# A change to a kernel

A Trainium2 kernel in raw Bass. Each change is traced through the code before it is run; then its result is given, and at the end why.

## The inputs

From the reference program:

~~~python
D_MODEL = 1024
BATCH = 1
SEQ = 512
DEPTH = 2
N_MIXERS = 2
N_A_LAYERS = (DEPTH + 1) // 2
N_B_LAYERS = DEPTH // 2
DIL_CONFIGS = ((128, 1), (512, 4), (2048, 16))
N_GROUPS = len(DIL_CONFIGS)
A_HEADS = 8
A_HEAD_DIM = 128
A_WIDTH = A_HEADS * A_HEAD_DIM
A_QKV_COLS = 3 * N_GROUPS * A_WIDTH
B_HEADS = 8
Q_LORA = 256
KV_LORA = 128
NOPE_DIM = 128
ROPE_DIM = 64
V_DIM = 128
QK_DIM = NOPE_DIM + ROPE_DIM
B_IN_COLS = Q_LORA + KV_LORA + ROPE_DIM
D_FF = 4 * D_MODEL
ROPE_THETA = 10000.0
EPS = 1e-6
Q_BLOCK = 128
NEG_FILL = -1e30
POOL_WINDOWS = (2, 4, 8, 16)
N_POOL_GROUPS = 4
POOL_GROUP_DIM = D_MODEL // 16
POOL_WIDTH = N_POOL_GROUPS * POOL_GROUP_DIM
HEAD_DIM = 64
N_Q_HEADS = D_MODEL // 128
N_KV_HEADS = 2
GROUP = N_Q_HEADS // N_KV_HEADS
Q_WIDTH = N_Q_HEADS * HEAD_DIM
KV_WIDTH = N_KV_HEADS * HEAD_DIM
WINDOW = 128
ROT_DIM = HEAD_DIM // 4
ROPE_THETA_2 = 500000.0
CONV_WIDTH = D_MODEL // 4
CONV_K = 3
N_BRANCHES = 3
FFN_K = 3
ALPHA = (2 * DEPTH) ** 0.25
def setup_inputs(seed=0):
    out = dict(first_inputs(seed))
    for name, value in second_inputs(seed + 1).items():
        if name != "x":
            out[name + "_2"] = value
    return out
def setup_inputs(seed=0):
    import zlib
    import numpy as np
    out = dict(_drawn_inputs(seed))
    spreads = {}
    factors = {'a_q_gain': 6.308,
     'a_k_gain': 5.762,
     'b_q_a_gain': 8.0,
     'b_kv_a_gain': 2.864,
     'b_q_gain': 8.0,
     'b_k_gain': 8.0,
     'pool_scale_2': 2.824,
     'attn_sinks_2': 59.568}
    for name, (base, spread) in spreads.items():
        noise = np.random.default_rng([zlib.crc32(name.encode()), seed]).standard_normal(out[name].shape)
        drawn = base * np.exp(spread * noise) if base else spread * noise
        out[name] = __import__('jax').numpy.asarray(drawn.astype(out[name].dtype))
    for name, factor in factors.items():
        out[name] = (out[name] * factor).astype(out[name].dtype)
    return out
~~~

## The kernel

This version passes the check below. Parts that the changes do not touch are left out, as marked.

~~~python
from contextlib import ExitStack, contextmanager
import numpy as np
import concourse.bass as bass
from concourse import mybir
F32 = mybir.dt.float32
F32R = mybir.dt.float32r
BF16 = mybir.dt.bfloat16
I32 = mybir.dt.int32
ALU = mybir.AluOpType
ACT = mybir.ActivationFunctionType
AX_X = mybir.AxisListType.X
P = 128
S = 512
# ... lines 14 to 59 left out
HALVES = (slice(0, 256), slice(256, 512))
HALF_TURN = [i + 8 if i < 8 else i - 8 if i < 16 else i for i in range(32)]
# ... lines 62 to 129 left out
def block_program(nc, n_slabs, x_in, weights, consts, tables, masks_a, swaps_a, gains, table_h, layer_in, posn, out):
    with ExitStack() as ctx:
# ... lines 132 to 136 left out
        HH = sb("HH", [P, KT, S], F32R)
        HL = sb("HL", [P, KT, S], F32R)
# ... lines 139 to 149 left out
        arena = sb("arena", [P, 44 * S + 256])
# ... lines 151 to 153 left out
        def tiles(at, n=1):
            return arena[:, at * S:(at + n) * S]
        def tiles3(at, n):
            return tiles(at, n).rearrange("p (n s) -> p n s", s=S)
# ... lines 158 to 161 left out
        tab = tiles3(0, 4)
# ... lines 163 to 165 left out
        sq = tiles3(7, NSQ)
        sq_hi, sq_lo = MH[:, 6:8, :], ML[:, 6:8, :]
        rs = tiles3(11, 4)
        rsn = tiles(13)
        sq_first = tiles3(18, 8)
        sq_late = (tiles(8), tiles(9), tiles(10), tiles(14))
        xg, t1, t2 = tiles(15), tiles(16), tiles(17)
        hf = tiles3(15, NHF)
        rs_first = tiles(36)
        warm = tiles(36)
        relu = tiles3(18, 2)
        prob = tuple(tiles(18 + n) for n in range(6)) + tuple(
            arena[:, 42 * S + 256 + n * S:42 * S + 256 + (n + 1) * S] for n in range(2))
        pT = tiles3(16, 2)
        own = col[:, 0:32]
        st_both, st_other, st_least, st_gap, st_exp, st_weight = (
            xg[:, a:b] for a, b in ((0, 128), (128, 160), (160, 176), (176, 208), (208, 240), (240, 256)))
        qk = tiles3(24, 12)
        vA = tiles(36, 4).rearrange("p (t s) -> p t s", s=512)
        vB = arena[:, 40 * S:42 * S + 256].rearrange("p (t s) -> p t s", s=256)
        lat = tiles3(24, 4)
        msq = tiles3(28, 4)
        kR = tiles(32)
        kg, kt1, kt2 = tiles(18), tiles(19), tiles(20)
        m_in = tuple(tiles3(at, 5) for at in (33, 24))
        q_hi, k_hi = (tuple(tuple(tiles_r(at + n, 1) for n in range(first, first + 2)) for at in (33, 24)) for first in (0, 3))
        q_lo = (tuple(tiles_r(38 + n, 1) for n in range(2)), (HH[:, 5, :], HH[:, 6, :]))
        k_lo = (tuple(tiles_r(n, 1) for n in range(2)), (HH[:, 7, :], HL[:, 7, :]))
        m_sq = tiles3(4, 5)
        kr_hi, kr_lo = HH[:, 3, :], HH[:, 4, :]
        qr2 = (HL[:, 3:5, :], HL[:, 5:7, :])
        vM2 = tuple(tiles(at, 2).rearrange("p (t s) -> p t s", s=256) for at in (40, 9))
        rs_k = (tiles3(13, 2), tiles3(23, 20)[:, 0:20:19, :])
        smM, pTM = tuple(tiles(18 + n) for n in range(3)), tiles3(21, 2)
        XS = tiles3(26, 8)
        XS4 = XS.rearrange("p (n k) s -> p n k s", k=2)
        SH = tiles_r(34, 6).rearrange("p (m n t) -> p m n t", m=3, n=4)
        SL = tiles_r(5, 6).rearrange("p (m n t) -> p m n t", m=3, n=4)
        x_sum = [tiles(at, 2).rearrange("p (n t) -> p n t", n=4) for at in (40, 5, 7, 9)]
        t_raw = tiles(13, 4).rearrange("p (m j c) -> p m j c", m=4, j=2)
        t_hi, t_lo = (tuple(tiles_r(at + 8 * n, 4).rearrange("p (m j c) -> p m j c", m=4, j=2)
                            for n in range(2)) for at in (18, 22))
        tw_ffn, tw_up = (tiles(at, 3).rearrange("p (n t) -> p n t", t=256) for at in (40, 9))
        tw_out, up_out = tiles3(40, 2), tiles3(9, 2)
        hf2 = tiles3(11, 2)
        cosH, sinH = tiles(0), tiles(1)
        invc = tiles3(2, 2)
        mask_h = arena[:, 4 * S:4 * S + 256]
        posf = tiles(22)
        ang, red = sinH, cosH
        UP = 16 + S
        u = arena[:, 5 * S:5 * S + 2 * UP].rearrange("p (n s) -> p n s", s=UP)
        wsum = arena[:, 8 * S:8 * S + 2 * UP].rearrange("p (n s) -> p n s", s=UP)
        pooled = tiles3(11, 2)
        mg = tiles3(5, 8)
        ycv = tiles3(5, 8)
        hfH = tiles3(13, NHF)
        xc, gb = tiles3(16, 2), tiles3(18, 2)
        sg = tiles3(16, 4)
        silu = tiles3(15, 2)
        gc, cy = tiles3(20, 2), tiles3(22, 2)
        up_y, up_silu, up_hf = tiles3(5, 2), tiles(7), tiles(8)
        up_raw = [tiles(at, 2).rearrange("p (n t) -> p n t", t=S) for at in (26, 28, 30, 32)]
        rest = arena_r[:, 12 * S:18 * S].rearrange("p (n t) -> p n t", t=S)[:, 0:6:5, :]
        up_sums = [(MH[:, 6:8, :], ML[:, 6:8, :])] + [
            tuple(tiles_r(at, 2).rearrange("p (n t) -> p n t", t=S) for at in pair) for pair in ((34, 36), (38, 40))] + [
            (tiles_r(42, 2).rearrange("p (n t) -> p n t", t=S), rest)]
        XT4 = XT[:, :, :].rearrange("p (n k) s -> p n k s", k=2)
        gx_raw = [tiles(at, 2).rearrange("p (n t) -> p n t", t=256) for at in (24, 26, 28, 30)]
        gx = [(HH[:, 0:KT:2, 256:S], HL[:, 0:KT:2, 256:S])] + [
            tuple(tiles_r(at, 2).rearrange("p (n t) -> p n t", t=256) for at in pair)
            for pair in ((32, 34), (36, 38), (40, 42))]
        g_raw = [tiles(at, 2).rearrange("p (m c) -> p m c", c=256) for at in (20, 22)]
        g_hi, g_lo = ([tiles_r(at, 2).rearrange("p (m c) -> p m c", c=256) for at in pair] for pair in ((28, 24), (30, 26)))
        c_raw = [tiles(at, 2).rearrange("p (m c) -> p m c", c=256) for at in (5, 7)]
        c_hi, c_lo = ([tiles_r(at, 2).rearrange("p (m c) -> p m c", c=256) for at in pair] for pair in ((36, 42), (38, 13)))
        gy_raw = [tiles(at, 2).rearrange("p (n t) -> p n t", t=256) for at in (13, 18, 20, 22)]
        gy = [tuple(x[:, 2 * m:2 * m + 2, :].rearrange("p a (b t) -> p (a b) t", t=256) for x in (MH, ML)) for m in range(4)]
        tw_conv = [tiles(at, 3).rearrange("p (n t) -> p n t", t=256) for at in (18, 20)]
        tw_gate, gate_out = tiles(13, 3).rearrange("p (n t) -> p n t", t=256), tiles3(13, 2)
        CP = 2 + S
        cx = arena[:, 24 * S:24 * S + 2 * CP].rearrange("p (n s) -> p n s", s=CP)
        qh = tiles3(27, 5)
        kzH = tiles3(32, 2)
        vzH = tiles(34, 2).rearrange("p (h t s) -> p h t s", h=2, s=P)
        vtH = tiles(36)
        smH = tiles3(36, 3)
        out_raw = tiles(41)
        smH3 = tuple(tiles(36 + n) for n in range(3))
        pTH = tiles3(39, 2)
# ... lines 256 to 261 stand in the diff
        const_load, gain_load, out_done = sem("const_load"), sem("gain_load"), sem("out_done")
        q_first, warm_ready = sem("q_first"), sem("warm_ready")
        table_load, mask_load = sem("table_load"), sem("mask_load")
        table_h_load, layer_load = sem("table_h_load"), sem("layer_load")
        w_load = [sem(f"w_load{i}") for i in range(SLOTS)]
        w_hi, w_used = sem("w_hi"), sem("w_used")
        w_lo = [sem(f"w_lo{i}") for i in range(SLOTS)]
        w_first = sem("w_first")
        acc_free = [sem("acc_free0"), sem("acc_free1")]
        split_src, split_hi, split_done = sem("split_src"), sem("split_hi"), sem("split_done")
        sq_ready, sq_used = sem("sq_ready"), sem("sq_used")
        sq_low, qk_kept, ones_ready = sem("sq_low"), sem("qk_kept"), sem("ones_ready")
        ts_ready = sem("ts_ready")
        pre_ready = sem("pre_ready")
        rs_ready, qk_done = sem("rs_ready"), sem("qk_done")
        att_s, att_m, att_e, att_n = sem("att_s"), sem("att_m"), sem("att_e"), sem("att_n")
        ap_s, ap_m, ap_e, ap_x, ap_g, ap_w = (sem(f"ap_{n}") for n in "smexgw")
        ap_n, ap_t, ap_c, ap_v, ap_o, ap_h = (sem(f"ap_{n}") for n in "ntcvoh")
        att_t, att_c, att_o, att_h = sem("att_t"), sem("att_c"), sem("att_o"), sem("att_h")
        lat_taken = sem("lat_taken")
        mp_gained, mp_copied, mp_rope = sem("mp_gained"), sem("mp_copied"), sem("mp_rope")
        mp_turned, kr_gained, kr_turned = sem("mp_turned"), sem("kr_gained"), sem("kr_turned")
        lat_sq, lat_sum, lat_rs = sem("lat_sq"), sem("lat_sum"), sem("lat_rs")
        mp_proj, mp_sq, mp_added, mp_sum = sem("mp_proj"), sem("mp_sq"), sem("mp_added"), sem("mp_sum")
        mp_rs, mp_done, mp_v, mp_free, mp_low = sem("mp_rs"), sem("mp_done"), sem("mp_v"), sem("mp_free"), sem("mp_low")
        mn_hi, mn_low = sem("mn_hi"), sem("mn_low")
        ang_ready, trig_ready = sem("ang_ready"), sem("trig_ready")
        pool_ready, mix_done, mix_taken = sem("pool_ready"), sem("mix_done"), sem("mix_taken")
        low_done = sem("low_done")
        qh_done = sem("qh_done")
        gate_ready, att_out = sem("gate_ready"), sem("att_out")
        gt_hi, gt_low, gt_first, gt_copied = sem("gt_hi"), sem("gt_low"), sem("gt_first"), sem("gt_copied")
        gt_sum, gt_gate = sem("gt_sum"), sem("gt_gate")
        gy_sum, gy_hi, gy_done = sem("gy_sum"), sem("gy_hi"), sem("gy_done")
        gx_sum, gx_hi, gx_done = sem("gx_sum"), sem("gx_hi"), sem("gx_done")
        vt_ready, vt_turned = sem("vt_ready"), sem("vt_turned")
        h_ready = sem("h_ready")
        ln_half, ln_mean, ln_x, ln_tile = sem("ln_half"), sem("ln_mean"), sem("ln_x"), sem("ln_tile")
        ln_rest, ln_off, ln_ms, ln_dsq = sem("ln_rest"), sem("ln_off"), sem("ln_ms"), sem("ln_dsq")
        ln_var, x_final = sem("ln_var"), sem("x_final")
        ln_last, ln_sum, sq_half = sem("ln_last"), sem("ln_sum"), sem("sq_half")
        off_ready, centred = sem("off_ready"), sem("centred")
        rs_half, src_half, hi_half = sem("rs_half"), sem("src_half"), sem("hi_half")
        dve_held, pe_held = sem("dve_held"), sem("pe_held")
        xs_ready, xs_sum, xs_hi, xs_done = sem("xs_ready"), sem("xs_sum"), sem("xs_hi"), sem("xs_done")
        raw_taken, tw_hi, tw_low, tw_sum = sem("raw_taken"), sem("tw_hi"), sem("tw_low"), sem("tw_sum")
        tw_first, tw_copied = sem("tw_first"), sem("tw_copied")
        up_sum, up_hi, up_done = sem("up_sum"), sem("up_hi"), sem("up_done")
        up_tap, up_a, up_gate = sem("up_tap"), sem("up_a"), sem("up_gate")
        y_ready, silu_ready = sem("y_ready"), sem("silu_ready")
        block = ctx.enter_context(nc.Block())
        def held(eng, sem):
            eng.sem_inc(sem, 1)
        def bank(g, n):
            return ps[:, 4 * g.mod(2) + n, :]
        def flat(g, at, n):
            base = 4 * S * g.mod(2) + at
            return psf[:, base:base + n]
        def h_bank(g, at):
            return (4 * g.mod(2) + at) % 8
        def h_scores(g, j, h, w):
            return ps[:, h_bank(g, 4 + j % 2), h * w:(h + 1) * w]
        def h_turned(g, at, n):
            base = h_bank(g, 6) * S + at
            return psf[:, base:base + n]
        def h_out(g):
            base = h_bank(g, 7) * S
            return psf[:, base:base + P]
        def a_window(i):
            return (64, 192) if i == 0 else (0, 192) if i == 3 else (0, 256)
        def a_steps(hd):
            for unit in range(4):
                for half in range(2):
                    layout, i = 1 - unit // 2, 2 * (unit % 2) + half
                    first, width = a_window(i) if layout else (0, 256)
                    yield unit, half, layout, i, first, width
        def a_stat(layout, i, hd, kind):
            at = 16 * layout + 4 * i + 2 * hd + kind
            return own[:, at:at + 1]
        def a_out(g, hd):
# ... lines 342 to 365 left out
        def wait_taken(eng, g, parts=FREE):
            eng.wait_ge(acc_free[g.mod(2)], g.div(2).times(FREE).value(FREE + parts))
# ... lines 368 to 413 left out
        def _(act):
# ... lines 415 to 569 left out
            def a_exps(pair, hd):
                for n, (unit, half, layout, i, first, width) in enumerate(a_steps(hd)):
# ... lines 572 to 718 left out
            for t, width in enumerate((256, 128)):
# ... lines 720 to 831 left out
            def m_exps(j):
# ... lines 833 to 838 left out
                for k, at in enumerate((2, 4, 6)):
# ... lines 840 to 856 left out
            act_f(sinH, ang, ACT.Sin)
            act_f(cosH, red, ACT.Sin).then_inc(trig_ready, 1)
            def closing(nslab, beta, end=False):
# ... lines 860 to 884 left out
                if end:
                    act_f(t2H, bank(gl, 1), ACT.Copy, scale=-1.0).then_inc(off_ready, 1)
                for k, at in enumerate(HALVES):
# ... lines 888 to 896 left out
                for k, t in enumerate(END_ORDER if end else range(KT)):
# ... lines 898 to 1023 left out
            for layer in turns(c, DEPTH2, H_LAYER):
# ... lines 1025 to 1036 left out
                act_f(qh[:, 4, :], bank(g, 0), ACT.Copy).then_inc(acc_free[g.mod(2)], 1)
                act_f(vtH, bank(g, 1), ACT.Copy).then_inc(vt_ready, 1)
                gkv = g
                def values_out():
                    act.wait_ge(vt_turned, hl.value(1))
                    vps = bank(gkv, 2).rearrange("p (t s) -> p t s", s=P)
                    act_f(vzH[:, 0, :, 0:64], vps[:, :, 0:64], ACT.Copy).then_inc(acc_free[gkv.mod(2)], 1)
                    act_f(vzH[:, 1, :, 64:P], vps[:, :, 64:P], ACT.Copy).then_inc(acc_free[gkv.mod(2)], 2)
# ... lines 1045 to 1051 left out
                for t in range(4):
                    act_f(qh[:, t, :], bank(g, t), ACT.Copy).then_inc(acc_free[g.mod(2)], 1)
# ... lines 1054 to 1076 left out
                def gate_slab(n, low, half):
                    n, at = (s + (SLOTS + n)).mod(SLOTS), slice(512 * half, 512 * half + 512)
# ... lines 1079 to 1095 left out
                def turned(j):
                    w = 2 * P if j % 4 == 0 else 4 * P
                    act.wait_ge(att_t, (a + j).value(1))
                    act_f(pTH[:, j % 2, 0:w], h_turned(gate, 0, w), ACT.Copy).then_inc(att_c, 1)
                def high(j):
                    act.wait_ge(att_o, (a + j).value(1))
                    at = slice((j % 4) * P, (j % 4 + 1) * P)
# ... lines 1103 to 1110 left out
                for i in range(H_STEPS + 3):
                    if 2 <= i < H_STEPS + 2:
                        turned(i - 2)
# ... lines 1114 to 1142 left out
                for half in range(2):
                    for b, k in enumerate((1, 2, 1)):
# ... lines 1145 to 1176 left out
        def _(pe):
# ... lines 1178 to 1204 left out
            def features(nslab, xh, xl, ready, first=0, n_tiles=4, width=512, per_slab=2, between=None, at=1, inside=None,
                         high_ready=None, each_bank=False):
                n_k = nslab * per_slab
                def body(g, slot, k, kt):
# ... lines 1209 to 1221 left out
                    if kt == 0 and high_ready is not None:
                        for n, at in enumerate(HALVES):
# ... lines 1224 to 1285 left out
            def a_scores(g, pair, hd, q):
# ... lines 1287 to 1290 left out
                for unit, half, layout, i, first, width in a_steps(hd):
                    if hd and half == 0:
                        pe.wait_ge(ap_m, 16 * pair + 2 * unit + 2)
                    dst, r = bank(g, unit)[:, 256 * half:256 * half + 256], slice(i * P, (i + 1) * P)
                    if layout:
                        keys = slice(i * P - 64 + first, i * P - 64 + first + width)
# ... lines 1297 to 1361 left out
            def layer_sums(m, n):
                at = slice(256 * (n % 2), 256 * (n % 2) + 256)
# ... lines 1364 to 1368 left out
            def twist_set(k, sums, gate=False, inside=None):
# ... lines 1370 to 1372 left out
                def product(at, left, right, opens, closes):
                    x_hi, x_lo = right
                    w_hi_lo = left
                    for n, (w, x) in enumerate(((0, x_hi), (0, x_lo), (1, x_hi))):
# ... lines 1377 to 1379 left out
                for j in range(2):
                    slot = (s + j).mod(SLOTS)
                    wait_low(s + j)
                    for p in range(2):
# ... lines 1384 to 1392 left out
                        def plain(t, odd):
                            at = slice(256 * t, 256 * t + 256)
# ... lines 1395 to 1503 left out
            def m_query_sums(n, b):
                pe.wait_ge(mp_added, n)
                for k in range(M_PER):
                    h, r = k // 4, slice(k % 4 * P, (k % 4 + 1) * P)
# ... lines 1508 to 1526 left out
            def m_score(j):
                pair, h, r = j // M_PER, j // 4 % 2, slice((j % 4) * P, (j % 4 + 1) * P)
# ... lines 1529 to 1543 left out
                rope = qr2[pair % 2][:, h, r]
                mm(m_scores(j), rope, kr_hi, start=False, stop=False)
                mm(m_scores(j), rope, kr_lo, start=False, stop=True).then_inc(att_s, 1)
# ... lines 1547 to 1603 left out
            def closing(nslab, xh, xl, end=False):
# ... lines 1605 to 1617 left out
                for j in range(nslab - 2):
# ... lines 1619 to 1622 left out
                    if j == 0:
                        wait_set_free(pe, gl)
                        pe.wait_ge(ln_half, ln.value(1))
                        mm(bank(gl, 0), half_w, t1H, start=True, stop=True).then_inc(ln_mean, 1)
# ... lines 1627 to 1637 left out
                mm(bank(gl, 1), mean_w, t1H, start=True, stop=False, skip_group_check=True)
# ... lines 1639 to 1643 left out
                for k, b in enumerate((2, 0)):
# ... lines 1645 to 1647 left out
                if end:
# ... lines 1649 to 1652 left out
                    for dst in kept:
                        mm(dst, ident, t2H, start=False, stop=True).then_inc(centred, 1)
# ... lines 1655 to 1702 left out
            for layer in turns(c, DEPTH2, H_LAYER):
# ... lines 1704 to 1712 left out
                gkv = features(2, HH, HL, nothing, n_tiles=2, width=256, per_slab=4)
                features(4, HH, HL, nothing, between=lambda: turn_values(gkv))
# ... lines 1715 to 1739 left out
                def score(j):
                    t, n = j // 4, j % 4
                    keys = slice(0, P) if n == 0 else slice((n - 1) * P, (n + 1) * P)
                    w = P if n == 0 else 2 * P
                    if j == 0:
                        pe.wait_ge(qh_done, hl.times(5).value(5))
# ... lines 1746 to 1748 left out
                    for h in range(2):
                        op = mm(h_scores(gate, j, h, w), qh[:, t, n * P:(n + 1) * P], kzH[:, h, keys],
# ... lines 1751 to 1787 left out
                for half in range(2):
                    for b, (k, at, ready) in enumerate(branches):
# ... lines 1790 to 1806 left out
        def _(dve):
# ... lines 1808 to 1944 left out
            def a_masked(g, pair, hd):
                for n, (unit, half, layout, i, first, width) in enumerate(a_steps(hd)):
# ... lines 1947 to 2086 left out
            def twist_sums(k, tw, copied=None, done=None):
# ... lines 2088 to 2091 left out
                v.tensor_tensor(tw[:, 0:5:4], tw[:, 5:6].broadcast_to((P, 2, 256)), tw_bank(g, 1), ALU.add)\
                    .then_inc(free, 2)
                dve.drain()
                v.tensor_tensor(tw[:, 1:3], tw[:, 4:5].broadcast_to((P, 2, 256)), tw_bank(g, 2), ALU.add)
# ... lines 2096 to 2100 left out
            def twist_hidden(i, sp):
                dve.wait_ge(split_hi, sp.value(2 * i + 2))
                at = slice(2 * i, 2 * i + 2)
# ... lines 2104 to 2110 left out
            def input_sums(layer):
# ... lines 2112 to 2127 left out
                for m, raw_sum in enumerate((s2, s3, s4)):
# ... lines 2129 to 2237 left out
            def rope_high(pair, h):
                r = slice(64 * h, 64 * h + 64)
                v.tensor_tensor(qr2[pair % 2][r, h, :], t1[r, :], t2[r, :], ALU.add)
            def rope_low(pair, h):
                r, other = slice(64 * h, 64 * h + 64), slice(64 - 64 * h, P - 64 * h)
# ... lines 2243 to 2247 left out
            def add_rope_squares(first, rope):
                for h in range(2):
                    rows = slice(64 * h, 64 * h + 64)
                    op = v.tensor_tensor(m_sq[rows, first + h, :], m_sq[rows, first + h, :], rope[rows, :], ALU.add)
# ... lines 2252 to 2328 left out
            def m_low(j):
                dve.wait_ge(att_h, (a + j).value(1))
                at = slice((j % 4) * P, (j % 4 + 1) * P)
# ... lines 2332 to 2338 left out
            def reduced(dst, shift):
                v.tensor_scalar(t1H, dst, 1.0 / TWO_PI, 0.25 * shift, ALU.mult, ALU.add)
                dve.drain()
                v.tensor_scalar(t1H, t1H, ROUND, ROUND, ALU.add, ALU.subtract)
                dve.drain()
                for part in (6.28125, 0.0019350051879882812, 3.0199157663446332e-07):
                    v.scalar_tensor_tensor(out=dst, in0=t1H, scalar=-part, in1=dst, op0=ALU.mult, op1=ALU.add)
# ... lines 2346 to 2352 left out
            v.tensor_copy(t2H, posf.bitcast(I32))
            dve.drain()
            v.tensor_scalar(ang, t2H, cst[:, C_FREQ:C_FREQ + 1], None, ALU.mult)
            v.tensor_scalar(red, t2H, cst[:, C_FREQ:C_FREQ + 1], None, ALU.mult)
# ... lines 2357 to 2371 left out
            v.tensor_scalar(cosH, cosH, cst[:, C_ISROT:C_ISROT + 1], cst[:, C_NOTROT:C_NOTROT + 1], ALU.mult, ALU.add)
            dve.drain().then_inc(h_ready, 1)
            def closing(nslab, scale, gamma, beta, end=False):
# ... lines 2375 to 2380 left out
                add(t1H, x[0], x[1])
                add(t2H, x[2], x[3])
                dve.drain()
                add(t1H, t1H, t2H).then_inc(ln_half, 1)
# ... lines 2385 to 2399 left out
                for t in range(4, KT):
# ... lines 2401 to 2404 left out
                    if t > 4:
                        dve.drain()
                        op = add(t1H, x[4], x[5]) if t == 5 else add(t1H, t1H, x[t])
# ... lines 2408 to 2420 left out
                def off(t):
                    if end:
                        return v.tensor_tensor(x[t], x[t], t2H, ALU.add)
                    return v.tensor_tensor(x[t], x[t], bank(gl, 1), ALU.subtract)
                def scaled(t, at=slice(0, S)):
# ... lines 2426 to 2511 left out
                if more:
                    twist_low(k + 2 * sets)
            def down_before_twist(sets, scale):
                k, s = c.at["tw"].n, c.at["slab"] + 2 * sets
                twist_raw(k, s)
                residual(sets, 0, scale)
                twist_low(k)
                twist_raw(k + 1, s + 2)
                twist_low(k + 1)
                residual(sets, 1, scale)
                twist_raw(k + 2, s + 4)
            def up_part(first, sets):
                n_twist, more = H_TWIST.get(first, 0), first + sets in H_TWIST
                if n_twist:
                    up_twisted(first, n_twist, more)
                if paired(first):
                    k, g, s = c.at["tw"].n, c.take("group", 2), c.take("slab", 4)
                    residual_of(g, s + 2, 0)
                    if more:
                        twist_raw(k + 1, s + 6)
                    residual_of(g + 1, s + 3, 1)
                    if more:
                        twist_low(k + 1)
                        twist_raw(k + 2, s + 8)
                    return
                for k in range(n_twist, sets):
                    n = c.take("up")
                    g, _ = skip_set(4)
                    yb = 4 * ((sets - 1 - k) % 2)
                    def tap(w, t):
                        at = L_TAPS + 4 * (w * UP_SETS + first + k) + t
                        return lpar[:, at:at + 1]
                    for w in (1, 0):
                        for t in range(4):
                            if w:
                                dve.wait_ge(y_ready, n.times(4).value(t + 1))
                            y = ycv[:, yb + t, 2 - w:S]
                            op = v.scalar_tensor_tensor(out=y, in0=bank(g, t)[:, 0:S - 2 + w], scalar=tap(w, t), in1=y,
                                                        op0=ALU.mult, op1=ALU.add)
                            if not w:
                                op.then_inc(acc_free[g.mod(2)], 1)
                        dve.drain()
                    def make(t, tile):
                        dve.wait_ge(silu_ready, n.times(2).value(t + 1))
                        return v.tensor_tensor(tile, silu[:, t, :], ycv[:, yb + 2 + t, :], ALU.mult)
                    split(2, make, hfH, parts(MH, ML, 2 * k))
                    if first == 0 and k == sets - 2:
                        up_input_sums(2 * (c.at["tw"].n - 24) // H_SUMS)
                if first == 0:
                    down_before_twist(sets, ALPHA)
                    return
                residual(sets, 0)
                if first != H_PARTS[-1][0]:
                    residual(sets, 1)
            for layer in turns(c, DEPTH2, H_LAYER):
                hl, hl_slab = c.take("hl"), c.at["slab"]
                g0, _ = skip_set(4)
                gkv, _ = skip_set(2)
                gq, _ = skip_set(4)
                for t in range(2):
                    v.memset(u[:, t, 0:16], 0.0)
                    v.memset(cx[:, t, 0:2], 0.0)
                v.memset(kzH[64:P, 0, :], 0.0)
                v.memset(kzH[0:64, 1, :], 0.0)
                v.memset(vzH[:, 0, :, 64:P], 0.0)
                v.memset(vzH[:, 1, :, 0:64], 0.0)
                gate_input_sums(gy_raw, gy_sum)
                dve.drain()
                for t in range(2):
                    wait_taken(dve, g0, t + 1)
                    src, n_levels = u[:, t, :], 2 + 2 * t
                    for level in range(n_levels):
                        w = 1 << level
                        rows = slice(64, P) if level == n_levels - 1 else slice(0, P)
                        dst = wsum[rows, level % 2, 2 * w - 1:UP]
                        v.tensor_tensor(dst, src[rows, 2 * w - 1:UP], src[rows, w - 1:UP - w], ALU.add)
                        dve.drain()
                        src = wsum[:, level % 2, :]
                    for rows, lvl in ((slice(0, 64), n_levels - 2), (slice(64, P), n_levels - 1)):
                        v.tensor_tensor(pooled[rows, t, :], wsum[rows, lvl % 2, 16:UP], invc[rows, t, :], ALU.mult)
# ... lines 2592 to 2610 stand in the diff
                    v.tensor_tensor(gy[m][1], gy_raw[m], gy[m][0], ALU.subtract).then_inc(gy_done, 1)
# ... lines 2612 to 2626 stand in the diff
                gate, _ = skip_set(4)
                c.take("group")
                wait_taken(dve, g0)
                dve.wait_ge(layer_load, hl.times(16).value(16))
                for t in range(2):
                    v.tensor_tensor(cx[:, t, 2:CP], gc[:, t, :], xc[:, t, :], ALU.mult)
                dve.drain()
                for w in (2, 1, 0):
                    for t in range(2):
                        tap = lpar[:, L_CONV + 2 * w + t:L_CONV + 2 * w + t + 1]
                        if w == 2:
                            v.tensor_scalar(cy[:, t, :], cx[:, t, 2:CP], tap, None, ALU.mult)
                        else:
                            v.scalar_tensor_tensor(out=cy[:, t, :], in0=cx[:, t, w:w + S], scalar=tap, in1=cy[:, t, :],
                                                   op0=ALU.mult, op1=ALU.add)
                    dve.drain()
                p = c.take("split", 4)
                dve.sem_inc(split_src, 2)
                def mixed_lows():
                    for t in range(2):
                        dve.wait_ge(split_hi, (p + t).value(1))
                        v.tensor_tensor(ML[:, t, :], pooled[:, t, :], MH[:, t, :], ALU.subtract).then_inc(split_done, 1)
                def gated():
                    for t in range(2):
                        v.tensor_tensor(hfH[:, t, :], gb[:, t, :], cy[:, t, :], ALU.mult).then_inc(split_src, 1)
                def gated_lows():
                    for t in range(2):
                        dve.wait_ge(split_hi, (p + (2 + t)).value(1))
                        v.tensor_tensor(ML[:, 6 + t, :], hfH[:, t, :], MH[:, 6 + t, :], ALU.subtract).then_inc(split_done, 1)
                beside = {0: mixed_lows, 1: gated, 3: gated_lows}
                def softmax(j, here, before):
                    w, w1 = (P if n % 4 == 0 else 2 * P for n in (j, j - 1))
                    b, b1 = 16 + 8 * (j % 2), 16 + 8 * ((j - 1) % 2)
                    mx, den = col[:, 8 + 2 * (j % 2):10 + 2 * (j % 2)], col[:, b1 + 2:b1 + 4]
                    sink = lpar[:, L_SINK + 2 * (j // 4):L_SINK + 2 * (j // 4) + 2]
                    if here:
                        for h in range(2):
                            v.tensor_tensor_reduce(out=smH[:, j % 3, h * w:(h + 1) * w], in0=here(h, w),
                                                   in1=mask_h[:, 256 - w:256], scale=1.0, scalar=NEG, op0=ALU.add,
                                                   op1=ALU.max, accum_out=mx[:, h:h + 1])
                    if before:
                        before()
                        v.tensor_tensor(den, den, col[:, b1 + 4:b1 + 6], ALU.add)
                    dve.drain()
                    if here:
                        v.scalar_tensor_tensor(out=mx, in0=mx, scalar=H_SCALE, in1=sink, op0=ALU.mult, op1=ALU.max)
                    if before:
                        v.reciprocal(den, den)
                    dve.drain()
                    if here:
                        v.tensor_tensor(col[:, b + 6:b + 8], sink, mx, ALU.subtract)
                        v.tensor_scalar(col[:, b:b + 2], mx, -1.0, None, ALU.mult).then_inc(att_m, 1)
                    if before:
                        for h in range(2):
                            p = smH[:, (j - 1) % 3, h * w1:(h + 1) * w1]
                            op = v.tensor_scalar(p, p, den[:, h:h + 1], None, ALU.mult)
                        op.then_inc(att_n, 1)
                def out_at(j):
                    at = slice((j % 4) * P, (j % 4 + 1) * P)
                    return MH[:, 2 + j // 4, at], ML[:, 2 + j // 4, at]
                a = c.take("att", H_STEPS)
                def low_part(j):
                    dve.wait_ge(att_h, (a + j).value(1))
                    h, lo = out_at(j)
                    v.tensor_tensor(lo, out_raw[:, (j % 4) * P:(j % 4 + 1) * P], h, ALU.subtract).then_inc(low_done, 1)
                for i in range(H_STEPS + 4):
                    if i < H_STEPS:
                        dve.wait_ge(att_s, (a + i).value(1))
                        held(dve, dve_held)
                    if i <= H_STEPS:
                        softmax(i, i < H_STEPS and (lambda h, w: h_scores(gate, i, h, w)),
                                i > 0 and (lambda: dve.wait_ge(att_e, (a + i).value(0))))
                    if i in beside:
                        beside[i]()
                    if i >= 4:
                        low_part(i - 4)
                dve.sem_inc(acc_free[1 - gate.mod(2)], FREE)
                def merged_low(s, first):
                    for t in range(first, first + 4):
                        dve.wait_ge(split_hi, (s + t).value(1))
# ... lines 2707 to 2709 left out
                for half in range(2):
                    for b, k in enumerate((1, 2, 1)):
# ... lines 2712 to 2782 left out
def weight_stream(a):
    out = []
    w = a["a_w_qkv"][0].reshape(D, 3, A_GROUPS, A_HEADS, P)
    for pair in range(A_HEADS // 2):
        h = slice(2 * pair, 2 * pair + 2)
# ... lines 2788 to 2802 left out
    for pair in range(B_HEADS // 2):
        h = slice(2 * pair, 2 * pair + 2)
# ... lines 2805 to 2809 left out
    for layer in range(DEPTH2):
# ... lines 2811 to 2821 left out
        for half in range(2):
            at = slice(512 * half, 512 * half + 512)
# ... lines 2824 to 2839 left out
def constants():
# ... lines 2841 to 2855 left out
    def rope(d):
        freqs = 10000.0 ** (-np.arange(0, d, 2, dtype=f) / f(d))
        angle = (np.arange(S, dtype=f)[:, None] * freqs.astype(f)[None, :]).T
        cos, sin = np.cos(angle), np.sin(angle)
        return np.concatenate([cos, cos]), np.concatenate([sin, -sin])
    cos_a, sin_a = rope(128)
    cos_b, sin_b = (np.concatenate([t, t]) for t in rope(64))
# ... lines 2863 to 2918 left out
def kernel(**inputs):
# ... lines 2920 to 2924 left out
    arrays = {
# ... lines 2926 to 2934 left out
        "positions": np.ascontiguousarray(np.broadcast_to(a["positions_2"], (P, S))),
# ... lines 2936 to 2944 left out
~~~

## The check

Each version is built for the chip and then run in the instruction-level simulator with its race detector on. The run must end, and the outputs must be finite and agree with the reference within bounds. A version can fail by a data race, a semaphore race, a deadlock, NaN or inf, wrong values, a read of memory that it has not written, or a refusal by the build. The simulator fills memory that was never written with NaN and refuses most reads of bytes that still belong to an earlier tile.

## Change 1, to the kernel above

~~~diff
--- before.py
+++ after.py
@@ -256,6 +256,7 @@
         rsH, dsq = tiles(37), tiles(38)
         sq8 = tuple(tiles(at) for at in (20, 21, 22, 23, 21, 13, 14, 15))
         t1H, t2H = tiles(40), tiles(41)
+        turn1, turn2 = tiles3(9, 2), tiles3(40, 2)
         ps = ctx.enter_context(nc.psum_tensor("ps", [P, 8, S], F32))
         psf = ps[:, :, :].rearrange("p b s -> p (b s)")
         x_load = [sem(f"x_load{n}") for n in range(4)]
@@ -2592,19 +2593,25 @@
                     dve.drain()
                     v.tensor_tensor(pooled[:, t, :], pooled[:, t, :], u[:, t, 16:UP], ALU.subtract)\
                         .then_inc(pool_ready, 1)
-                def rope(t):
-                    wait_taken(dve, *((gq, t + 1) if t < 4 else (gkv, 1)))
-                    v.stream_shuffle(t2H, qh[:, t, :], HALF_TURN)
-                    v.tensor_tensor(t1H, qh[:, t, :], cosH, ALU.mult)
+                def turned(tiles, taken):
+                    n = len(tiles)
+                    x = qh[:, tiles[0]:tiles[0] + n, :]
+                    cos, sin = (table.unsqueeze(1).broadcast_to((P, n, S)) for table in (cosH, sinH))
+                    wait_taken(dve, *taken)
+                    v.stream_shuffle(turn2[:, 0:n, :], x, HALF_TURN)
+                    v.tensor_tensor(turn1[:, 0:n, :], x, cos, ALU.mult)
                     dve.drain()
-                    v.tensor_tensor(t2H, t2H, sinH, ALU.mult)
+                    v.tensor_tensor(turn2[:, 0:n, :], turn2[:, 0:n, :], sin, ALU.mult)
                     dve.drain()
-                    if t < 4:
-                        op = v.tensor_tensor(qh[:, t, :], t1H, t2H, ALU.add)
-                    else:
-                        v.tensor_tensor(kzH[0:64, 0, :], t1H[0:64, :], t2H[0:64, :], ALU.add)
-                        op = v.tensor_tensor(kzH[64:P, 1, :], t1H[64:P, :], t2H[64:P, :], ALU.add)
+                def rope_key():
+                    turned((4,), (gkv, 1))
+                    for h, rows in enumerate((slice(0, 64), slice(64, P))):
+                        op = v.tensor_tensor(kzH[rows, h, :], turn1[rows, 0, :], turn2[rows, 0, :], ALU.add)
                     op.then_inc(qh_done, 1)
+                    dve.drain()
+                def rope_queries(t):
+                    turned((t, t + 1), (gq, t + 2))
+                    v.tensor_tensor(qh[:, t:t + 2, :], turn1, turn2, ALU.add).then_inc(qh_done, 2)
                     dve.drain()
                 for m in range(4):
                     dve.wait_ge(gy_hi, 4 * layer + m + 1)
@@ -2612,15 +2619,13 @@
                 u0 = UNITS * layer
                 gate_raw(u0, hl_slab + 10)
                 gate_raw(u0 + 1, hl_slab + 11)
-                rope(4)
+                rope_key()
                 for n in range(2):
                     gate_low(u0 + n)
                     gate_raw(u0 + (2 + n), hl_slab + (12 + n))
-                rope(0)
-                rope(1)
+                rope_queries(0)
                 gate_low(u0 + 2)
-                rope(2)
-                rope(3)
+                rope_queries(2)
                 twist_sums(10 * layer, tw_conv[0], gt_copied, gt_sum)
                 gate_low(u0 + 3)
                 twist_sums(10 * layer + 1, tw_conv[1], gt_copied, gt_sum)
~~~

### Trace

1. Hunks in order.
   - Hunk 1 adds `turn1, turn2 = tiles3(9, 2), tiles3(40, 2)`, giving arena tiles 9-10 and 40-41, each `[P, 2, 512]`. `t1H, t2H` (tiles 40, 41) remain.
   - Hunk 2 replaces `rope(t)` by `turned`, `rope_key` and `rope_queries`. It touches tiles 9, 10, 40, 41, `qh` (27-31), `kzH` (32-33), `cosH`/`sinH` (0, 1), `acc_free` waits and `qh_done`.
   - Hunk 3 replaces the calls: one key call, then queries (0, 1) and queries (2, 3), with the gate and twist calls in the same places.

2. Is every element still rotated by the same formula? Before, for each t, `t2H` was the shuffle times `sinH`, `t1H` was `qh` times `cosH`, and the two were added. Now `turn2[:, 0:n, :]` is the shuffle, `turn1[:, 0:n, :]` the cosine product, and the sum goes to `qh[:, t:t + 2, :]`. With tiles (0, 1), x is `qh[:, 0:2, :]`; with (2, 3), `qh[:, 2:4, :]`; with (4,), `qh[:, 4:5, :]` of shape `[P, 1, 512]`. The table becomes `[P, n, 512]` with step 0 in the middle, so both tiles meet the same position at the same column. The shuffle works across partitions, so a longer free dimension keeps its meaning. The key writes `kzH[0:64, 0, :]` and `kzH[64:P, 1, :]`, as before.

3. Are the operands legal? The tensor_tensor inputs have three dimensions, and `tw[:, 5:6].broadcast_to((P, 2, 256))` already feeds a step-0 middle dimension to `v.tensor_tensor`. All operands are SBUF and fp32. In the key adds both inputs and the output start at partition 0, or all at 64, so the Trainium skill's VectorE hang over two SBUF inputs in different quadrants does not apply. The shuffle takes `[P, 2, 512]` on both sides; the Trainium skill does not say anything that limits it to one free dimension, and the two tiles are contiguous (1024 elements). The builder's own handling of `unsqueeze` and of a 3-D shuffle is not on the page, which leaves a small residue of doubt.

4. Do the waits cover every ACT write? ACT runs `act_f(qh[:, t, :], bank(g, t), ACT.Copy).then_inc(acc_free[g.mod(2)], 1)` for t = 0 to 3.
   - The pair at t = 0 waits with parts t + 2 = 2, so copies 0 and 1 have finished.
   - The pair at t = 2 waits with parts 4, so copies 2 and 3 have finished.
   - The key waits on `(gkv, 1)`; the first increment of that group is on the copy into `qh[:, 4, :]`.

   These are the old thresholds 2, 4 and 1; the dropped thresholds 1 and 3 were weaker and are implied. The star call `wait_taken(dve, *taken)` unpacks `(g, parts)` in the right order.

5. Can the later wait block? The first pair now waits for copy 1 where it used to wait first for copy 0. The four copies stand in one bare loop on ACT with nothing between them, and the old `rope(1)` needed copy 1 before any other DVE call anyway. No new cycle arises.

6. `qh_done` per layer: the key adds 1 on its second add, each pair adds 2, so 1 + 2 + 2 = 5. PE does `pe.wait_ge(qh_done, hl.times(5).value(5))` at j = 0. For the first layer the target is 5, for the second 10, both reached only after the final pair. An increment of 2 from a compute instruction is already used by `.then_inc(free, 2)`. Every increment is from DVE, in order.

7. Same-engine hazards. The Trainium skill says that VectorE's automatic pipeline flush does not make a read after a write safe without a wait.
   - Shuffle and cosine product write different tiles, then `dve.drain()`.
   - The in-place sine product on `turn2` is followed by `dve.drain()`.
   - The add reads both and writes `qh` or `kzH`, and another `dve.drain()` stands after it, before the next shuffle overwrites `turn2`.

   `kzH`'s zero memsets precede drains in the pooling code and cover the other halves. The old drains are all kept.

8. Who else holds tiles 9-10 (columns 4608 to 5631)? `wsum` runs from 4096 to 4096 + 2·528 = 5152, so it covers tile 9 and 32 columns of tile 10. Its last read is the `pooled` product at t = 1; a `dve.drain()` follows, and the final subtract reads `u` and `pooled`. Both are on DVE, so `turn1`'s first write comes after them.
   - `pooled` is tiles 11-12, kept for `mixed_lows`, and begins at column 5632, exactly where `turn1` ends.
   - `c_raw` is tiles 5-6 and 7-8, ending at 4608, exactly where `turn1` begins.
   - `c_hi`/`c_lo` are 36-37, 42-43, 38-39 and 13-14; `tw_conv` is 18-22; `gy_raw` is 13-14 and 18-23.

   None of these meets `turn1`.

9. Could the part of tile 10 past column 5152 still be read by an earlier phase, such as `ycv` (5-12), `up_out` (9-10), `SL` (5-10) or `vM2`? Those are previous layers' or feed-forward buffers. `turn1`'s first write follows the wait on `gkv`'s copy, whose projection reads `HH`/`HL`, the split input after that previous phase. PE had issued its reads earlier and finishes matmuls in program order; ACT's copy of `gkv` is behind its own old work. That closes the cross-engine side.

10. Could `mg` (5-12) be written early over `turn1`? `pooled` shares its tiles 11-12 and is read at i = 0 of the attention loop, so `mg` is filled after that. Attention begins only after `qh_done` 5, behind `turn1`'s last read.

11. Tiles 40-41: the old code wrote both in every `rope` call; the key now writes only 40, and the pairs write both. `pTH` (39-40) and `out_raw` (41) are written by ACT after scores, hence after `qh_done`. `c_lo[0]` ends at tile 39 and `c_hi[1]` begins at 42. No new overlap arises.

12. Names: the parameter `tiles` shadows the helper, but inside `turned` it is used only as a tuple. ACT's `turned` is in a different function. No printed call to the removed DVE `rope(t)` remains.

13. Weighing: counts, waits, drains and values all close. The riskiest new access is `turn1` over tiles 9-10, closed by the drain after the last `wsum` read and by the exact borders with `c_raw` and `pooled`. The residue is unseen code and the builder's view of the 3-D shuffle. The forecast is a pass.

Verdict before the run: it passes the check (chance of passing: 87 in 100).

### Result

The version passed the check. It also gave the right result on a Trainium2 chip.

## Why change 1 passed

A near version failed with a data race:

~~~text
RaceCondition: Single-core race (core 0)
WRITE(arena) without proper synchronization with prior op READ(arena_r_49) which is PE instruction #7672, but this WRITE is only synchronized with PE instructions through #7657.
Prior Instruction I-14238 :  PE Matmult out=[dt.float32@ps_set+3328:[[4096, 128], [1, 256]]] in=[dt.float32r@MH_set:[[4096, 128], [1, 256]], dt.float32r@arena_r_49_set+19456:[[22784, 128], [1, 128]]] start_tensor_calc=False stop_tensor_calc=False tile_size=(128, 128) tile_position=(0, 0) 
[cut]
~~~

From that version to this one:

~~~diff
--- before.py
+++ after.py
@@ -257,5 +257,5 @@
         sq8 = tuple(tiles(at) for at in (20, 21, 22, 23, 21, 13, 14, 15))
         t1H, t2H = tiles(40), tiles(41)
-        turn1, turn2 = tiles3(38, 2), tiles3(40, 2)
+        turn1, turn2 = tiles3(9, 2), tiles3(40, 2)
         ps = ctx.enter_context(nc.psum_tensor("ps", [P, 8, S], F32))
         psf = ps[:, :, :].rearrange("p b s -> p (b s)")
~~~

The easiest place to break is where `turn1` sits. In the near version `tiles3(38, 2)` put it on tiles 38-39, which are also `c_lo[0]`, from `c_hi, c_lo = ... ((36, 42), (38, 13))`.

The message's read fits that buffer. The row stride 22784 is the arena's 44 · 512 + 256, and offset 19456 is 38 · 512. The operand is 128 wide, paired with a 256-wide `MH`, which fits the low-weight term `(1, x_hi)` of `product`. PE instruction #7672 reads it, while the write is ordered only after PE #7657.

The message as printed, which is cut, does not name the writing instruction. The two versions differ only in where `turn1` sits, and in the printed code only the cosine product writes it; the call is likely the one in `rope_queries(0)`, which stands after `gate_low(u0 + n)`; that function's body is left out.

The rule comes from the code and the message: scratch may not overlay weights that PE has still to read unless a wait covers that read. `dve.drain()` orders only DVE.

With `turn1` on `tiles3(9, 2)`, columns 4608 to 5631, it starts where `c_raw` ends and ends where `pooled` begins. `wsum` reaches column 5152, but its last read is an earlier DVE product followed by a drain. The simulator run passed, and the chip run was right.

The trace in hindsight. The forecast was right. Step 8 decided it: it put `c_lo` on 38-39 and 13-14, clear of `turn1`, and closed `wsum` with the drain after the `pooled` product. Recounted, 4096 + 1056 = 5152 holds, as do the borders 4608 and 5632. Checked steps: none is false.

Step 9 rests partly on left-out lines for the earlier users of tile 10, and step 10 on unseen writes of `mg`. Step 5 reads the four ACT copies as a bare loop, though lines after it are left out.

The pass settles step 3's doubt about `unsqueeze` and the three-dimensional shuffle in the builder, and the chip result agrees with the values. The trace did not spell out that PE's reads of `c_lo[0]` make tiles 38-39 unsafe.

To carry over. When a change widens a scratch buffer inside a hand-laid arena, list every alias of the added tiles that is live between its first write and last read. Include operands that PE has yet to read, because a drain on the writing engine does not order them.
